# A change to a kernel

A Trainium2 kernel in raw Bass. Each change is traced through the code before it is run; then its result is given, and at the end why.

## The inputs

From the reference program:

~~~python
D_MODEL = 1024
BATCH = 1
SEQ = 512
DEPTH = 2
HEAD_DIM = 64
A_WIDTH = D_MODEL // 2
A_HEADS = A_WIDTH // HEAD_DIM
CHUNK = 128
B_WIDTH = D_MODEL // 2
CONV_WIDTH = 31
IN_WIDTH = 2 * A_WIDTH + 2 * B_WIDTH
ATTN_HEADS = D_MODEL // HEAD_DIM
DILATED_PATTERNS = ((128, 1), (512, 4), (2048, 16))
BLOCK = 128
ROPE_THETA = 10000.0
D_FF = 2816
FFN_CONV_WIDTH = 3
EPS = 1e-6
NEG = -1e30
NSA_Q_HEADS = 6
NSA_KV_HEADS = 2
NSA_HPG = NSA_Q_HEADS // NSA_KV_HEADS
NSA_WIDTH = NSA_Q_HEADS * HEAD_DIM
N_BRANCH = 3
NSA_KV_COLS = N_BRANCH * 2 * NSA_KV_HEADS * HEAD_DIM
CMP_BLOCK = 32
CMP_STRIDE = 16
CMP_HIDDEN = 64
SEL_BLOCK = 64
SEL_TOP_N = 16
WINDOW = 512
FORCE_SCORE = 1.0e4
GLA_HEADS = 6
GLA_DK = 32
GLA_DV = 64
GLA_WIDTH = GLA_HEADS * GLA_DV
GLA_GATE_RANK = 16
GLA_GATE_NORM = 16.0
GLA_CHUNK = 64
POOL_WINDOWS = (2, 4, 8, 16)
POOL_GROUPS = 4
POOL_GROUP = 64
POOL_WIDTH = POOL_GROUPS * POOL_GROUP
MIX_WIDTH = NSA_WIDTH + GLA_WIDTH + POOL_WIDTH
D_FF_2 = 4 * D_MODEL
def setup_inputs(seed=0):
    out = dict(first_inputs(seed))
    for name, value in second_inputs(seed + 1).items():
        if name != "x":
            out[name + "_2"] = value
    return out
def setup_inputs(seed=0):
    import zlib
    import numpy as np
    out = dict(_drawn_inputs(seed))
    spreads = {}
    factors = {'even_norm_g': 2.928,
     'even_b_in': 2.966,
     'even_v_ln_g': 8.0,
     'even_v_ln_b': 8.0,
     'even_b_s': 5.792,
     'even_conv_ln_g': 4.707,
     'even_conv_ln_b': 5.315,
     'odd_norm_g': 8.0,
     'ffn_norm_g': 2.909,
     'ffn_conv_b': 2.888,
     'cmp_pos_2': 22.687,
     'gla_b_gate_2': 8.0,
     'gla_norm_g_2': 23.32,
     'pool_scale_2': 22.406,
     'cmp_w1_2': 2.687}
    for name, (base, spread) in spreads.items():
        noise = np.random.default_rng([zlib.crc32(name.encode()), seed]).standard_normal(out[name].shape)
        drawn = base * np.exp(spread * noise) if base else spread * noise
        out[name] = jnp.asarray(drawn.astype(out[name].dtype))
    for name, factor in factors.items():
        out[name] = (out[name] * factor).astype(out[name].dtype)
    return out
~~~

## The kernel

This version passes the check below. Parts that the changes do not touch are left out, as marked.

~~~python
from contextlib import ExitStack
import numpy as np
import concourse.bass as bass
from concourse import mybir
F32 = mybir.dt.float32
F32R = mybir.dt.float32r
I32 = mybir.dt.int32
ALU = mybir.AluOpType
ACT = mybir.ActivationFunctionType
AX = mybir.AxisListType
P = 128
T = 512
TT = T // P
D = 1024
DC = D // P
HALF = D // 2
HC = HALF // P
TAPS = 31
PAD = TAPS - 1
FF = 2816
FC = FF // P
# ... lines 22 to 24 left out
HD = 64
PAIRS = D // P
NSA_PAIRS = 3
N_CMP = 31
CMP_BLOCK, CMP_STRIDE = 32, 16
GLA_CHUNK = 64
GLA_CHUNKS = T // GLA_CHUNK
DEPTH2 = 2
EPS = 1e-6
# ... lines 34 to 36 left out
SCORE_SCALE = HD ** -0.5
# ... lines 38 to 40 left out
RANK = 16
GLA_DK, GLA_DV = 32, 64
GK = 3 * GLA_DK
POOL_PAD = 16
GATE_ROW = 32
E_IN = 0
E_OUT = E_IN + 16
F_UP = [E_OUT + DC, 0]
F_DOWN = [F_UP[0] + 2 * FC, 0]
O_QKV = F_DOWN[0] + FC
O_OUT = O_QKV + 3 * PAIRS
F_UP[1] = O_OUT + DC
F_DOWN[1] = F_UP[1] + 2 * FC
# ... lines 54 to 65 left out
VEC_AT = {}
VEC_COLS = 0
for _n, _w in VECS:
    VEC_AT[_n] = VEC_COLS
# ... lines 70 to 76 left out
for _n, _w in TABLES:
# ... lines 78 to 81 left out
ADD = {n: 2 * HC + DC * i for i, n in enumerate(f"ln{a}_{l}" for l in range(DEPTH2) for a in (1, 2))}
ORDER = (2, 3, 4, 5, 6, 7, 0, 1)
NORM, _at = {}, 0
for _i, (_n, _w) in enumerate([("even", DC), ("v", HC), ("conv", HC), ("f0", DC), ("odd", DC), ("f1", DC), ("final", DC)]
# ... lines 86 to 91 stand in the diff
def make_tables():
    t = {}
# ... lines 94 to 99 left out
    for base in (0, HD):
# ... lines 101 to 110 left out
    t["cos"] = np.tile(np.cos(ang), (4, 1))
    t["sin"] = np.tile(np.sin(ang), (4, 1))
# ... lines 113 to 128 left out
    last = CMP_STRIDE * np.arange(N_CMP)[None, None, :] + CMP_BLOCK - 1
# ... lines 130 to 132 left out
        rows = slice(HD * (g % 2), HD * (g % 2) + HD)
# ... lines 134 to 138 left out
def program(nc, wstream, xt, vecs, tables, spatial_w, spatial_b, gate_w, pool_w, cmp_w1, cmp_w2, cmp_p, out):
    with ExitStack() as ctx:
        def sb(name, shape, dt=F32, scope=ctx):
            return scope.enter_context(nc.sbuf_tensor(name, shape, dt))
        def sem(name):
            return ctx.enter_context(nc.semaphore(name))
        PS = ctx.enter_context(nc.psum_tensor("PS", [P, 8, T], F32))
        X = sb("X", [P, DC, T])
        HH = sb("HH", [P, DC, T], F32R)
        HL = sb("HL", [P, DC, T], F32R)
        RAW = sb("RAW", [P, 2, D])
        WH = sb("WH", [P, 2, D], F32R)
        WL = sb("WL", [P, 2, D], F32R)
        VEC = sb("VEC", [P, VEC_COLS])
        TAB = sb("TAB", [P, TAB_COLS])
        MU = sb("MU", [P, T])
        VAR = sb("VAR", [P, T])
        RSTD = sb("RSTD", [P, T])
        def vec(name, j=0):
            return VEC[:, VEC_AT[name] + j:VEC_AT[name] + j + 1]
        def tab(name):
            at, w = TAB_AT[name]
            return TAB[:, at:at + w]
        with ExitStack() as even:
            NB = sb("NB", [P, DC, T], scope=even)
            CB = sb("CB", [P, HC, PAD + T], scope=even)
            CONV = sb("CONV", [P, HC, T], scope=even)
            SIG = sb("SIG", [P, T], scope=even)
            U = sb("U", [P, HC, T], scope=even)
            V = sb("V", [P, HC, T], scope=even)
            VTOK = sb("VTOK", [P, TT, HALF], scope=even)
            WS = sb("WS", [P, 2 * HC, P], scope=even)
# ... lines 171 to 176 stand in the diff
            ML = sb("ML", [P, FC, T], F32R, scope=ffn)
# ... lines 178 to 185 stand in the diff
            QR = sb("QR", [P, T], scope=odd)
            KR = sb("KR", [P, T], scope=odd)
            RT = sb("RT", [P, 2, T], scope=odd)
            VT = sb("VT", [P, TT, P], scope=odd)
# ... lines 190 to 196 left out
        with ExitStack() as mixer:
            ZT = sb("ZT", [P, Z_TILES, T], scope=mixer)
# ... lines 199 to 207 left out
            PC = sb("PC", [P, 8, N_CMP], scope=mixer)
# ... lines 209 to 213 left out
            GVTOK = sb("GVTOK", [P, TT, 6 * GLA_DV], scope=mixer)
# ... lines 215 to 217 left out
            GB = sb("GB", [GK, 2, T], scope=mixer)
            DEC = sb("DEC", [GK, 2, GLA_CHUNKS], scope=mixer)
            ST = sb("ST", [GK, 2, GLA_CHUNKS, GLA_DV], scope=mixer)
            AT = sb("AT", [P, 2, T], scope=mixer)
            PU = sb("PU", [P, 2, POOL_PAD + T], scope=mixer)
            PA = sb("PA", [P, POOL_PAD + T], scope=mixer)
            PD = sb("PD", [P, POOL_PAD + T], scope=mixer)
            with ExitStack() as compress:
                W1 = sb("W1", [P, 2, CMP_BLOCK, HD], scope=compress)
                TB = sb("TB", [P, CMP_BLOCK, N_CMP], scope=compress)
# ... lines 228 to 233 left out
        with ExitStack() as ffn2:
            NB2 = sb("NB2", [P, DC, T], scope=ffn2)
# ... lines 236 to 241 left out
        w_lo = sem("w_lo")
        tile_done = sem("tile_done")
        x_loaded = sem("x_loaded")
        c_loaded = sem("c_loaded")
        s_loaded = sem("s_loaded")
        out_stored = sem("out_stored")
        y_done = sem("y_done")
        x_ready = sem("x_ready")
        h_hi = sem("h_hi")
        h_lo = sem("h_lo")
        n_sq = sem("n_sq")
        n_sum = sem("n_sum")
        n_add = sem("n_add")
        n_cent = sem("n_cent")
        n_var = sem("n_var")
        n_std = sem("n_std")
# ... lines 258 to 263 stand in the diff
        e_conv = sem("e_conv")
        e_vaff = sem("e_vaff")
        e_vt = sem("e_vt")
# ... lines 267 to 272 stand in the diff
        f_mid = sem("f_mid")
# ... lines 274 to 279 stand in the diff
        o_hi = sem("o_hi")
        o_lo = sem("o_lo")
# ... lines 282 to 368 left out
        def _(pool):
# ... lines 370 to 373 left out
            for l in range(DEPTH2):
# ... lines 375 to 379 left out
                for n in range(2):
# ... lines 381 to 389 left out
                    for half, win in ((0, PA), (1, PD)):
                        rows = slice(half * HD, (half + 1) * HD)
# ... lines 392 to 404 left out
        def _(act):
            def split_hi(i, c, first=False):
                b = c % 2
                act.wait_ge(w_loaded[b], 16 * (i + c // 2 + 1))
                if not first:
                    act.wait_ge(tile_done, 2 * i + c - 1)
                act.activation(WH[:, b, :], RAW[:, b, :], ACT.Copy).then_inc(w_hi, 1)
            def squares(buf, src, order, ready, base):
                for q, n in enumerate(order):
                    act.wait_ge(ready, base + q + 1)
                    act.activation(buf[:, n, :], src[:, n, :], ACT.Square).then_inc(n_sq, 1)
            def root(inst):
                act.wait_ge(n_var, inst + 1)
                act.activation(VAR[:], VAR[:], ACT.Sqrt).then_inc(n_std, 1)
            def rows_hi(buf, base):
# ... lines 420 to 451 stand in the diff
                act.wait_ge(e_vt, t + 1)
                act.activation(VTOK[:, t, :], PS[:, 4 + t, :], ACT.Copy).then_inc(e_vtok, 1)
            for n in range(HC):
                act.wait_ge(e_y, n + 1)
                act.activation(HH[:, n, :], Y[:, n, :], ACT.Copy).then_inc(h_hi, 1)
# ... lines 457 to 492 stand in the diff
                    for i in range(TT):
                        w = (i + 1) * P
                        act.wait_ge(at_max, 8 * u + 4 * e + i + 1)
                        row = PB[:, e, ROW_AT[i]:ROW_AT[i] + w]
                        act.activation(row, row, ACT.Exp, scale=-1.0, bias=NEGMAX[:, 4 * e + i:4 * e + i + 1],
                                       accum_out=SUM[:, 4 * e + i:4 * e + i + 1]).then_inc(at_exp, 1)
            def keep_pt(u, PT=PT):
# ... lines 500 to 514 stand in the diff
            def heads_out(j):
                act.wait_ge(at_o, j + 1)
                act.activation(OH[:, bass.ds(j, 1), :], PS[:, 2, :], ACT.Copy).then_inc(o_hi, 1)
# ... lines 518 to 527 stand in the diff
                c = 3 * (r + 1)
                split_hi(base + 3 * m, c + 1)
                exps(j)
# ... lines 531 to 540 stand in the diff
                    pair_step(m, r)
            pair_step(PAIRS // 2 - 1, 0)
            exps(PAIRS - 1)
            keep_pt(PAIRS - 1)
            heads_out(PAIRS - 1)
# ... lines 546 to 560 stand in the diff
            def mix_layer(l):
                z0 = L_IN[l]
                def keep(s):
                    split_hi(0, z0 + s + 1)
                    act.wait_ge(tile_done, z0 + s + 1)
                    ps = PS[:, (z0 + s) % 2, :]
                    if s == Z_GATE:
                        ins = act.activation(ZT[:, s, :], ps, ACT.Identity, bias=tab("bias_row"))
                    elif Z_PU <= s < Z_PU + 2:
                        act.wait_ge(m_zero, l + 1)
                        ins = act.activation(PU[:, s - Z_PU, POOL_PAD:], ps, ACT.Copy)
                    else:
                        scale = -SCORE_SCALE if Z_Q <= s < Z_Q + NSA_PAIRS else 1.0
                        ins = act.activation(ZT[:, s, :], ps, ACT.Copy, scale=scale)
                    ins.then_inc(z_kept, 1)
# ... lines 576 to 736 left out
        def _(pe):
            def project(i, c):
                b = c % 2
                pe.wait_ge(w_lo, 2 * i + c + 1)
                for k in range(DC):
                    w = slice(k * P, (k + 1) * P)
                    pe.matmul(PS[:, b, :], WH[:, b, w], HH[:, k, :], start=(k == 0), stop=False)
                    pe.matmul(PS[:, b, :], WH[:, b, w], HL[:, k, :], start=False, stop=False)
                    last = pe.matmul(PS[:, b, :], WL[:, b, w], HH[:, k, :], start=False, stop=(k == DC - 1))
                last.then_inc(tile_done, 1)
# ... lines 747 to 777 stand in the diff
                    sum_rows(NB, range(HC), 3, n_sq, NORM["v"][0], n_sum)
                project(0, s)
            for t in range(TT):
                for n in range(HC):
                    pe.wait_ge(e_vaff, n + 1)
# ... lines 783 to 789 stand in the diff
                    for e in range(2):
                        h = 2 * n + e
# ... lines 792 to 794 left out
            sum_rows(CONV, range(HC), 4, e_conv, HC * TAPS - HC, n_add)
            sum_rows(NB, range(HC), 5, n_sq, NORM["conv"][0], n_sum)
            pe.wait_ge(n_var, NORM["conv"][1] + 1)
            for k in range(DC):
# ... lines 799 to 820 stand in the diff
                        pe.wait_ge(f_mlo, FC * l + 2 * i + b + 1)
                        add_rows(down + i, b, MH[:, bass.ds(k, 1), :], ML[:, bass.ds(k, 1), :], False, False)
                for b in range(2):
                    k = FC - 2 + b
                    pe.wait_ge(f_mlo, FC * l + k + 1)
                    add_rows(down + FC // 2 - 1, b, MH[:, k, :], ML[:, k, :], False, b == 1)
# ... lines 827 to 842 left out
            def values(u, vt, PT=PT):
                for e in range(2):
                    pe.wait_ge(at_ptc, 2 * u + e + 1)
                    for k in range(TT):
# ... lines 847 to 864 stand in the diff
            def pair_scores(j):
                pe.wait_ge(o_rope, 2 * j + 2)
# ... lines 867 to 873 stand in the diff
            pe.wait_ge(o_raw, 1)
            project(base, 2)
            turn_v(0)
            pair_scores(0)
# ... lines 878 to 887 stand in the diff
                swap_k(j + 1)
                project(base + 3 * m, c + 2)
# ... lines 890 to 898 left out
            for k in range(DC):
                pe.wait_ge(o_lo, k + 1)
                if k == 0:
# ... lines 902 to 911 stand in the diff
                    if s == 0:
                        pe.wait_ge(h_lo, H_FILL[f"in{l}"] + DC)
# ... lines 914 to 1184 left out
        def _(dve):
            def split_lo(i, c):
                b = c % 2
                dve.wait_ge(w_hi, 2 * i + c + 1)
                dve.tensor_tensor(WL[:, b, :], RAW[:, b, :], WH[:, b, :].bitcast(F32), ALU.subtract).then_inc(w_lo, 1)
            def mean(bank, width, ready, count):
                dve.wait_ge(ready, count)
                dve.tensor_scalar(MU[:], PS[:, bank, :], 1.0 / width, None, ALU.mult)
                dve.drain()
# ... lines 1194 to 1205 stand in the diff
                    if n < DC:
                        dve.scalar_tensor_tensor(buf[:, n, :], src[:, n, :], vec(gain, n), RSTD[:], ALU.mult, ALU.mult)\
                           .then_inc(n_row, 1)
                    if n:
                        low(buf, n - 1, fill)
# ... lines 1211 to 1220 stand in the diff
                        dve.tensor_tensor(X[:, n, :], X[:, n, :], PS[:, n, :], ALU.add).then_inc(x_ready, 1)
# ... lines 1222 to 1236 stand in the diff
                    side, k = divmod(q, TAPS)
                    if k == 0:
                        dve.wait_ge(e_glu, 2 * side + 2)
                    for n in (2 * side, 2 * side + 1):
                        src = CB[:, n, k:k + T]
                        w = vec("even_conv_w", n * TAPS + k)
                        if k == 0:
                            ins = dve.tensor_scalar(CONV[:, n, :], src, w, vec("even_conv_b", n), ALU.mult, ALU.add)
                        else:
                            dve.wait_ge(e_conv, 2 * q + n % 2 - 1)
# ... lines 1247 to 1267 stand in the diff
            for n in range(HC + 1):
                if n < HC:
                    dve.wait_ge(e_mix, n + 1)
                    dve.tensor_tensor(MIX[:, n % 2, :].rearrange("p (a b) -> p a b", a=TT),
                                      PS[:, n, :].rearrange("p (a b) -> p a b", a=TT),
                                      BS[:, n:n + 1, :].to_broadcast([P, TT, P]), ALU.add)
                    dve.drain()
                    dve.tensor_tensor(Y[:, n, :], MIX[:, n % 2, :], U[:, n, :], ALU.mult).then_inc(e_y, 1)
                if n:
# ... lines 1277 to 1320 stand in the diff
                    dve.memset(SUM[:, 4 * e:4 * e + 4], 0.0)
                    for i in range(TT):
                        w = (i + 1) * P
                        row = slice(ROW_AT[i], ROW_AT[i] + w)
                        dve.tensor_tensor_reduce(PB[:, e, row], head_banks(e)[:, row], tab(mask)[:, T - w:T], 1.0, 3.0e38,
                                                 ALU.add, ALU.min, NEGMAX[:, 4 * e + i:4 * e + i + 1]).then_inc(at_max, 1)
            def divide(u, gates=None, PB=PB, SUM=SUM, RCP=RCP):
                for e in range(2):
                    dve.wait_ge(at_exp, 8 * u + 4 * e + 4)
                    dve.reciprocal(RCP[:, 4 * e:4 * e + 4], SUM[:, 4 * e:4 * e + 4])
                    dve.drain()
                    if gates is not None:
                        dve.tensor_tensor(RCP[:, 4 * e:4 * e + 4], RCP[:, 4 * e:4 * e + 4], gates(e), ALU.mult)
                        dve.drain()
                    for i in range(TT):
# ... lines 1336 to 1362 stand in the diff
                split_lo(base + 3 * m, c + 1)
                maxima(j, "dilated")
                divide(j)
                split_lo(base + 3 * m, c + 2)
# ... lines 1367 to 1372 stand in the diff
            pair_step(PAIRS // 2 - 1, 0)
            maxima(PAIRS - 1, "dilated")
            divide(PAIRS - 1)
# ... lines 1376 to 1388 stand in the diff
                    if n < DC:
                        dve.scalar_tensor_tensor(NB2[:, n, :], X[:, n, :], vec(gain, n), RSTD[:], ALU.mult, ALU.mult)\
                           .then_inc(n_row, 1)
                    if n and fill is not None:
                        low(X, n - 1, fill)
            def mix_layer(l):
# ... lines 1395 to 1399 left out
                def gate_logs():
                    dve.wait_ge(g_soft, l + 1)
                    ls = LS[:].rearrange("p (a b) c -> p a (b c)", a=2)
                    dve.scalar_tensor_tensor(ls, PS[:, 2:4, 0:4 * GK], 0.0, ls, ALU.min, ALU.subtract).then_inc(g_ls, 1)
                def chunked(x):
                    return x.rearrange("p a (c t) -> p a c t", t=GLA_CHUNK)
                def from_end():
                    dve.wait_ge(g_grow, l + 1)
                    for a in range(2):
                        bc = chunked(BC[:])[:, a]
                        ends = bc[:, :, GLA_CHUNK - 1:GLA_CHUNK].to_broadcast([GK, GLA_CHUNKS, GLA_CHUNK])
                        ins = dve.tensor_tensor(chunked(GB[:])[:, a], ends, bc, ALU.subtract)
# ... lines 1412 to 1460 left out
                def gate(b, jj, e):
                    return GT[:, :, 3 * (NSA_PAIRS * e + jj) + b]
# ... lines 1463 to 1664 left out
        first = np.concatenate([rank, none[:, :GATE_ROW - RANK], gates, none[:, :P - GATE_ROW - gates.shape[1]]], 1)
# ... lines 1666 to 1671 left out
        up, down = _by_columns(a["w_up_2"][l]), a["w_down_2"][l]
# ... lines 1673 to 1680 left out
        taps = np.concatenate([a["ffn_conv_w"][l], a["ffn_conv_b"][l][None]], 0)
# ... lines 1682 to 1718 left out
~~~

## The check

Each version is built for the chip and then run in the instruction-level simulator with its race detector on. The run must end, and the outputs must be finite and agree with the reference within bounds. A version can fail by a data race, a semaphore race, a deadlock, NaN or inf, wrong values, a read of memory that it has not written, or a refusal by the build. The simulator fills memory that was never written with NaN and refuses most reads of bytes that still belong to an earlier tile.

## Change 1, to the kernel above

~~~diff
--- before.py
+++ after.py
@@ -86,6 +86,10 @@
                               + [(f"ln{a}_{l}", DC) for l in range(DEPTH2) for a in (1, 2)]):
     NORM[_n] = (_at, _i)
     _at += _w
+ROWS, _at = {}, 0
+for _n, _w in [("v", HC), ("conv", HC), ("final", DC)] + [(f"ln{a}_{l}", DC) for l in range(DEPTH2) for a in (1, 2)]:
+    ROWS[_n] = _at
+    _at += _w
 H_FILL = {n: DC * i for i, n in enumerate(
     ["even", "even_out", "f0", "odd", "f1"] + [f"{a}{l}" for l in range(DEPTH2) for a in ("in", "out", "up")])}
 XR = {n: DC * i for i, n in enumerate(["f0", "odd", "f1", "final"] + [f"{a}{l}" for l in range(DEPTH2) for a in ("ln1_", "half", "ln2_")])}
@@ -171,6 +175,8 @@
             BS = sb("BS", [P, HC, P], scope=even)
             MIX = sb("MIX", [P, 2, T], scope=even)
             Y = sb("Y", [P, DC, T], scope=even)
+            ZE = sb("ZE", [P, 2, T], scope=even)
+            RSTDV = sb("RSTDV", [P, T], scope=even)
         with ExitStack() as ffn:
             NBF = sb("NBF", [P, DC, T], scope=ffn)
             MH = sb("MH", [P, FC, T], F32R, scope=ffn)
@@ -178,8 +184,10 @@
         ACCS = NBF[:, 0:2, :]
         SG = NBF[:, 2, :]
         MID = NBF[:, 3, :]
+        ZF = NBF[:, 4:6, :]
         with ExitStack() as odd:
             NBO = sb("NBO", [P, DC, T], scope=odd)
+            COSR, SINR = NBO[:, 0, :], NBO[:, 1, :]
             QRAW = sb("QRAW", [P, T], scope=odd)
             KRAW = sb("KRAW", [P, T], scope=odd)
             VRAW = sb("VRAW", [P, T], scope=odd)
@@ -258,6 +266,7 @@
         n_row = sem("n_row")
         e_pad = sem("e_pad")
         e_mask = sem("e_mask")
+        e_z = sem("e_z")
         e_sig = sem("e_sig")
         e_glu = sem("e_glu")
         e_gelu = sem("e_gelu")
@@ -267,6 +276,7 @@
         e_vtok = sem("e_vtok")
         e_mix = sem("e_mix")
         e_y = sem("e_y")
+        f_z = sem("f_z")
         f_acc = sem("f_acc")
         f_conv = sem("f_conv")
         f_silu = sem("f_silu")
@@ -274,6 +284,7 @@
         f_mhi = sem("f_mhi")
         f_mlo = sem("f_mlo")
         o_raw = sem("o_raw")
+        o_v = sem("o_v")
         o_perm = sem("o_perm")
         o_rope = sem("o_rope")
         o_vt = sem("o_vt")
@@ -420,32 +431,36 @@
                 for n in range(DC):
                     act.wait_ge(n_row, base + n + 1)
                     act.activation(HH[:, n, :], buf[:, n, :], ACT.Copy).then_inc(h_hi, 1)
+            def fill_scaled(buf, gain, ready, counts):
+                for n in range(DC):
+                    act.wait_ge(ready, counts[n])
+                    act.activation(HH[:, n, :], X[:, n, :], ACT.Identity, scale=vec(gain, n)).then_inc(h_hi, 1)
+                    act.activation(buf[:, n, :], X[:, n, :], ACT.Square).then_inc(n_sq, 1)
             split_hi(0, 0, first=True)
-            act.wait_ge(x_loaded, 32)
-            for n in ORDER:
-                act.activation(NB[:, n, :], X[:, n, :], ACT.Square).then_inc(n_sq, 1)
+            split_hi(0, 1, first=True)
+            act.wait_ge(c_loaded, 16)
+            fill_scaled(NB, "even_norm_g", x_loaded, [16] * (DC // 2) + [32] * (DC // 2))
             root(NORM["even"][1])
-            rows_hi(NB, NORM["even"][0])
             for j in range(HC):
-                split_hi(0, 2 * j + 1, first=(j == 0))
                 split_hi(0, 2 * j + 2)
-                act.wait_ge(tile_done, 2 * j + 2)
+                split_hi(0, 2 * j + 3)
+                act.wait_ge(e_z, 2 * j + 2)
                 if j:
                     act.wait_ge(e_glu, j)
-                act.activation(SIG[:], PS[:, 1, :], ACT.Sigmoid, bias=vec("even_b_in", 12 + j)).then_inc(e_sig, 1)
+                act.activation(SIG[:], ZE[:, 1, :], ACT.Sigmoid, bias=vec("even_b_in", 12 + j)).then_inc(e_sig, 1)
             for j in range(2 * HC):
                 s = 2 * HC + j
-                split_hi(0, s + 1)
+                split_hi(0, s + 2)
                 if j == 6:
                     root(NORM["v"][1])
-                act.wait_ge(tile_done, s + 1)
+                act.wait_ge(e_z, s + 1)
                 dst = V[:, j, :] if j < HC else U[:, j - HC, :]
-                act.activation(dst, PS[:, s % 2, :], ACT.Gelu_apprx_tanh,
+                act.activation(dst, ZE[:, s % 2, :], ACT.Gelu_apprx_tanh,
                                bias=vec("even_b_in", 4 + j if j < HC else j - HC)).then_inc(e_gelu, 1)
                 if j == 5:
                     squares(NB, V, range(HC), n_cent, 0)
             for n in range(HC):
-                act.wait_ge(n_row, NORM["v"][0] + n + 1)
+                act.wait_ge(n_row, ROWS["v"] + n + 1)
                 act.activation(V[:, n, :], NB[:, n, :], ACT.Identity, scale=vec("even_v_ln_g", n),
                                bias=vec("even_v_ln_b", n)).then_inc(e_vaff, 1)
             for t in range(TT):
@@ -457,36 +472,49 @@
             squares(NB, CONV, range(HC), n_cent, HC)
             root(NORM["conv"][1])
             for n in range(HC):
-                act.wait_ge(n_row, NORM["conv"][0] + n + 1)
+                act.wait_ge(n_row, ROWS["conv"] + n + 1)
                 act.activation(Y[:, HC + n, :], NB[:, n, :], ACT.Silu, scale=vec("even_conv_ln_g", n),
                                bias=vec("even_conv_ln_b", n))
                 act.drain()
                 act.activation(HH[:, HC + n, :], Y[:, HC + n, :], ACT.Copy).then_inc(h_hi, 1)
-            for k in range(DC):
-                split_hi(0, E_OUT + k + 1)
+            for k in range(2, DC + 1):
+                split_hi(0, E_OUT + k)
             def conv_ffn(l):
-                base = F_UP[l]
-                squares(NBF, X, ORDER, x_ready, XR[f"f{l}"])
+                base = F_UP[l] // 2
+                cv = f"ffn_conv{l}"
+                fill_scaled(NBF, f"ffn_norm_g{l}", x_ready, range(XR[f"f{l}"] + 1, XR[f"f{l}"] + DC + 1))
+                split_hi(base, 1)
                 root(NORM[f"f{l}"][1])
-                rows_hi(NBF, NORM[f"f{l}"][0])
-                cv = f"ffn_conv{l}"
-                def pair(i):
-                    w = VEC[:, bass.ds(VEC_AT[cv] + 8 * i, 8)]
-                    for b in range(2):
-                        split_hi(base // 2 + i, b + 1)
-                        act.wait_ge(tile_done, base + 2 * i + b + 1)
-                        act.activation(ACCS[:, b, :], PS[:, b, :], ACT.Identity, scale=w[:, 4 * b + 2:4 * b + 3],
-                                       bias=w[:, 4 * b + 3:4 * b + 4]).then_inc(f_acc, 1)
+                def last_tap(i, b, first=False):
+                    if b == 0 and not first:
+                        act.wait_ge(f_silu, FC * l + i)
+                    w = VEC[:, bass.ds(VEC_AT[cv] + 8 * i + 4 * b, 4)]
+                    act.wait_ge(f_z, 2 * FC * l + 2 * i + b + 1)
+                    act.activation(ACCS[:, b, :], ZF[:, b, :], ACT.Identity, scale=w[:, 2:3], bias=w[:, 3:4]).then_inc(f_acc, 1)
+                def gate(i):
                     act.wait_ge(f_conv, 2 * FC * l + 2 * i + 1)
                     act.activation(SG[:], ACCS[:, 0, :], ACT.Silu).then_inc(f_silu, 1)
+                def high(i):
                     act.wait_ge(f_mid, FC * l + i + 1)
                     act.activation(MH[:, bass.ds(i, 1), :], MID[:], ACT.Copy).then_inc(f_mhi, 1)
-                act.wait_ge(h_lo, H_FILL[f"f{l}"] + DC)
-                with act.Fori(0, FC) as i:
-                    pair(i)
-                with act.Fori(0, FC // 2) as i:
+                split_hi(base, 2)
+                last_tap(0, 0, first=True)
+                split_hi(base, 3)
+                last_tap(0, 1)
+                gate(0)
+                with act.Fori(1, FC) as i:
+                    split_hi(base + i, 2)
+                    last_tap(i, 0)
+                    high(i - 1)
+                    split_hi(base + i, 3)
+                    last_tap(i, 1)
+                    gate(i)
+                high(FC - 1)
+                down = F_DOWN[l] // 2
+                with act.Fori(1, FC // 2) as i:
                     for b in range(2):
-                        split_hi(F_DOWN[l] // 2 + i, b + 1)
+                        split_hi(down + i, b)
+                split_hi(down + FC // 2, 0)
             conv_ffn(0)
             def exps(u, PB=PB, NEGMAX=NEGMAX, SUM=SUM):
                 for e in range(2):
@@ -500,15 +528,13 @@
                 for e in range(2):
                     act.wait_ge(at_pt, 2 * u + e + 1)
                     act.activation(PT[:, e, :], head_banks(e)[:, 0:1280], ACT.Copy).then_inc(at_ptc, 1)
-            squares(NBO, X, ORDER, x_ready, XR["odd"])
-            root(NORM["odd"][1])
-            rows_hi(NBO, NORM["odd"][0])
+            fill_scaled(NBO, "odd_norm_g", x_ready, range(XR["odd"] + 1, XR["odd"] + DC + 1))
             def raw_q(m, c, b):
                 act.wait_ge(tile_done, O_QKV + 6 * m + c + 1)
                 act.activation(QRAW[:], PS[:, b, :], ACT.Copy, scale=-SCORE_SCALE).then_inc(o_raw, 1)
-            def raw(dst, m, c, b):
+            def raw_k(m, c, b):
                 act.wait_ge(tile_done, O_QKV + 6 * m + c + 1)
-                act.activation(dst[:], PS[:, b, :], ACT.Copy).then_inc(o_raw, 1)
+                act.activation(KRAW[:], PS[:, b, :], ACT.Copy).then_inc(o_raw, 1)
             def keep_vt(j):
                 act.wait_ge(o_perm, 3 * j + 3)
                 act.activation(VT[:], PS[:, 7, :].rearrange("p (a b) -> p a b", a=TT), ACT.Copy).then_inc(o_vt, 1)
@@ -518,10 +544,10 @@
             base = O_QKV // 2
             split_hi(base, 1)
             raw_q(0, 0, 0)
+            root(NORM["odd"][1])
             split_hi(base, 2)
-            raw(KRAW, 0, 1, 1)
+            raw_k(0, 1, 1)
             split_hi(base, 3)
-            raw(VRAW, 0, 2, 0)
             keep_vt(0)
             def pair_step(m, r):
                 j = 2 * m + r
@@ -531,10 +557,9 @@
                 raw_q(m, c, c % 2)
                 keep_pt(j)
                 split_hi(base + 3 * m, c + 2)
-                raw(KRAW, m, c + 1, (c + 1) % 2)
+                raw_k(m, c + 1, (c + 1) % 2)
                 heads_out(j)
                 split_hi(base + 3 * m, c + 3)
-                raw(VRAW, m, c + 2, c % 2)
                 keep_vt(j + 1)
             with act.Fori(0, PAIRS // 2 - 1) as m:
                 for r in range(2):
@@ -546,15 +571,15 @@
             for k in range(DC):
                 split_hi(0, O_OUT + k + 1)
             conv_ffn(1)
-            squares(NBF, X, ORDER, x_ready, XR["final"])
+            squares(NBF, X, range(DC), x_ready, XR["final"])
             root(NORM["final"][1])
-            rows_hi(X, NORM["final"][0])
+            rows_hi(X, ROWS["final"])
             def layer_norm(nm, fill):
-                squares(NB2, X, ORDER, n_cent, ADD[nm])
+                squares(NB2, X, range(DC), n_cent, ADD[nm])
                 root(NORM[nm][1])
                 bias = nm.replace("_", "_b")
                 for n in range(DC):
-                    act.wait_ge(n_row, NORM[nm][0] + n + 1)
+                    act.wait_ge(n_row, ROWS[nm] + n + 1)
                     act.activation(X[:, n, :], NB2[:, n, :], ACT.Identity, bias=vec(bias, n)).then_inc(x_new, 1)
                     if fill is not None:
                         act.activation(HH[:, n, :], NB2[:, n, :], ACT.Identity, bias=vec(bias, n)).then_inc(h_hi, 1)
@@ -747,31 +772,41 @@
             def add_rows(i, c, rh, rl, first, final, frees=None):
                 b = c % 2
                 pe.wait_ge(w_lo, 2 * i + c + 1)
-                for n in ORDER:
+                for n in ORDER if first else range(DC):
                     if frees and n in frees:
                         pe.wait_ge(*frees[n])
                     w = slice(n * P, (n + 1) * P)
                     pe.matmul(PS[:, n, :], WH[:, b, w], rh, start=first, stop=False)
                     pe.matmul(PS[:, n, :], WH[:, b, w], rl, start=False, stop=False)
                     last = pe.matmul(PS[:, n, :], WL[:, b, w], rh, start=False, stop=final)
-                    if final and n != ORDER[-1]:
+                    if final and n != DC - 1:
                         last.then_inc(y_done, 1)
                 last.then_inc(tile_done, 1)
-            def sum_rows(buf, order, bank, ready, base, done):
+            def sum_rows(buf, order, bank, ready, base, done, free=0):
                 for q, n in enumerate(order):
-                    pe.wait_ge(ready, base + q + 1)
+                    pe.wait_ge(ready, base + max(q, free) + 1)
                     pe.matmul(PS[:, bank, :], tab("ones"), buf[:, n, :], start=(q == 0),
                               stop=(q == len(order) - 1)).then_inc(done, 1)
+            def first_tile(i, buf, nm, fill):
+                pe.wait_ge(w_lo, 2 * i + 1)
+                for k in range(DC + 2):
+                    if k < DC:
+                        w = slice(k * P, (k + 1) * P)
+                        pe.wait_ge(h_lo, fill + k + 1)
+                        pe.matmul(PS[:, 0, :], WH[:, 0, w], HH[:, k, :], start=(k == 0), stop=False)
+                        pe.matmul(PS[:, 0, :], WH[:, 0, w], HL[:, k, :], start=False, stop=False)
+                        last = pe.matmul(PS[:, 0, :], WL[:, 0, w], HH[:, k, :], start=False, stop=(k == DC - 1))
+                        if k == DC - 1:
+                            last.then_inc(tile_done, 1)
+                    if k >= 2:
+                        n = k - 2
+                        pe.wait_ge(n_sq, NORM[nm][0] + n + 1)
+                        pe.matmul(PS[:, 2, :], tab("ones"), buf[:, n, :], start=(n == 0), stop=(n == DC - 1)).then_inc(n_sum, 1)
             pe.wait_ge(c_loaded, 32)
-            sum_rows(NB, ORDER, 2, n_sq, 0, n_sum)
-            pe.wait_ge(h_lo, DC)
-            for s in range(16):
-                if 2 <= s <= 8 and s % 2 == 0:
-                    pe.wait_ge(e_glu, s // 2)
-                elif 3 <= s <= 9:
-                    pe.wait_ge(e_sig, s // 2)
-                elif s >= 10:
-                    pe.wait_ge(e_gelu, s - 9)
+            first_tile(0, NB, "even", H_FILL["even"])
+            for s in range(1, 16):
+                if s >= 2:
+                    pe.wait_ge(e_z, s - 1)
                 if s == 12:
                     sum_rows(V, range(HC), 2, e_gelu, 0, n_add)
                 if s == 14:
@@ -783,7 +818,7 @@
                     last = pe.transpose(PS[:, 4 + t, n * P:(n + 1) * P], V[:, n, t * P:(t + 1) * P], tab("identity"))
                 last.then_inc(e_vt, 1)
             pe.wait_ge(e_mask, 1)
-            pe.wait_ge(e_gelu, 2 * HC)
+            pe.wait_ge(e_z, 16)
             for n in range(HC):
                 for t in range(TT):
                     pe.wait_ge(e_vtok, t + 1)
@@ -799,22 +834,19 @@
                 pe.wait_ge(h_lo, H_FILL["even_out"] + k + 1)
                 add_rows(0, E_OUT + k, HH[:, k, :], HL[:, k, :], k == 0, k == DC - 1)
             def conv_ffn(l):
-                sum_rows(NBF, ORDER, 2, n_sq, NORM[f"f{l}"][0], n_sum)
-                pe.wait_ge(h_lo, H_FILL[f"f{l}"] + DC)
-                pe.wait_ge(x_ready, XR[f"f{l}"] + DC)
                 base = F_UP[l] // 2
-                for b in range(2):
-                    project(base, b)
+                first_tile(base, NBF, f"f{l}", H_FILL[f"f{l}"])
+                project(base, 1)
                 with pe.Fori(1, FC) as i:
                     for b in range(2):
-                        pe.wait_ge(f_conv, 2 * FC * l + 2 * i + b - 1)
+                        pe.wait_ge(f_z, 2 * FC * l + 2 * i + b - 1)
                         project(base + i, b)
                 down = F_DOWN[l] // 2
                 done = 2 * FC * (l + 1)
                 for b in range(2):
                     pe.wait_ge(f_mlo, FC * l + b + 1)
                     add_rows(down, b, MH[:, b, :], ML[:, b, :], b == 0, False,
-                             {0: (f_conv, done - 1), 1: (f_conv, done)} if b == 0 else None)
+                             {0: (f_z, done - 1), 1: (f_z, done)} if b == 0 else None)
                 with pe.Fori(1, FC // 2 - 1) as i:
                     for b in range(2):
                         k = 2 * i + b
@@ -847,18 +879,15 @@
                         last = pe.matmul(PS[e * HD:(e + 1) * HD, 2, k * P:T], vt[:, k, e * HD:(e + 1) * HD],
                                          PT[:, e, COL_AT[k]:COL_AT[k] + (TT - k) * P], start=(k == 0), stop=(k == TT - 1))
                 last.then_inc(at_o, 1)
-            sum_rows(NBO, ORDER, 2, n_sq, NORM["odd"][0], n_sum)
-            pe.wait_ge(h_lo, H_FILL["odd"] + DC)
-            pe.wait_ge(x_ready, XR["odd"] + DC)
             base = O_QKV // 2
             def swap_q(j):
-                pe.wait_ge(o_raw, 3 * j + 1)
+                pe.wait_ge(o_raw, 2 * j + 1)
                 pe.matmul(PS[:, 5, :], tab("swap"), QRAW[:], start=True, stop=True).then_inc(o_perm, 1)
             def swap_k(j):
-                pe.wait_ge(o_raw, 3 * j + 2)
+                pe.wait_ge(o_raw, 2 * j + 2)
                 pe.matmul(PS[:, 6, :], tab("swap"), KRAW[:], start=True, stop=True).then_inc(o_perm, 1)
             def turn_v(j):
-                pe.wait_ge(o_raw, 3 * j + 3)
+                pe.wait_ge(o_v, j + 1)
                 for t in range(TT):
                     last = pe.transpose(PS[:, 7, t * P:(t + 1) * P], VRAW[:, t * P:(t + 1) * P], tab("identity"))
                 last.then_inc(o_perm, 1)
@@ -867,7 +896,7 @@
                 scores(0, QR, KR)
                 pe.wait_ge(o_vt, j + 1)
                 scores(1, QR, KR)
-            project(base, 0)
+            first_tile(base, NBO, "odd", H_FILL["odd"])
             project(base, 1)
             swap_q(0)
             swap_k(0)
@@ -878,10 +907,10 @@
             def pair_step(m, r):
                 j = 2 * m + r
                 c = 3 * (r + 1)
-                pe.wait_ge(o_raw, 3 * j + 2)
+                pe.wait_ge(o_raw, 2 * j + 2)
                 project(base + 3 * m, c)
                 turn_p(j)
-                pe.wait_ge(o_raw, 3 * j + 3)
+                pe.wait_ge(o_v, j + 1)
                 project(base + 3 * m, c + 1)
                 values(j, VT)
                 swap_q(j + 1)
@@ -902,10 +931,10 @@
                     pe.wait_ge(o_lo, DC)
                 add_rows(0, O_OUT + k, OH[:, k, :], OL[:, k, :], k == 0, k == DC - 1)
             conv_ffn(1)
-            sum_rows(NBF, ORDER, 2, n_sq, NORM["final"][0], n_sum)
+            sum_rows(NBF, range(DC), 2, n_sq, NORM["final"][0], n_sum, free=2)
             def layer_norm(nm):
-                sum_rows(X, ORDER, 2, x_ready, XR[nm], n_add)
-                sum_rows(NB2, ORDER, 3, n_sq, NORM[nm][0], n_sum)
+                sum_rows(X, range(DC), 2, x_ready, XR[nm], n_add, free=2)
+                sum_rows(NB2, range(DC), 3, n_sq, NORM[nm][0], n_sum)
             def mix_layer(l):
                 z0 = L_IN[l]
                 def tile(s):
@@ -1194,12 +1223,14 @@
             def centre(buf, order):
                 for n in order:
                     dve.tensor_tensor(buf[:, n, :], buf[:, n, :], MU[:], ALU.subtract).then_inc(n_cent, 1)
-            def spread(bank, width, eps, nm, chunks):
+            def spread(bank, width, eps, nm, chunks, meanwhile=None, rstd=RSTD):
                 base, inst = NORM[nm]
                 dve.wait_ge(n_sum, base + chunks)
                 dve.tensor_scalar(VAR[:], PS[:, bank, :], 1.0 / width, eps, ALU.mult, ALU.add).then_inc(n_var, 1)
+                if meanwhile:
+                    meanwhile()
                 dve.wait_ge(n_std, inst + 1)
-                dve.reciprocal(RSTD[:], VAR[:])
+                dve.reciprocal(rstd[:], VAR[:])
                 dve.drain()
             def rows(buf, src, gain, fill):
                 for n in range(DC + 1):
@@ -1211,10 +1242,14 @@
             def low(buf, n, fill):
                 dve.wait_ge(h_hi, fill + n + 1)
                 dve.tensor_tensor(HL[:, n, :], buf[:, n, :], HH[:, n, :].bitcast(F32), ALU.subtract).then_inc(h_lo, 1)
-            def add_out(out_no, last_slot, scale=None):
-                for q, n in enumerate(ORDER):
-                    if q < DC - 1:
-                        dve.wait_ge(y_done, (DC - 1) * out_no + q + 1)
+            def low_scaled(n, gain, fill):
+                dve.wait_ge(h_hi, fill + n + 1)
+                dve.scalar_tensor_tensor(HL[:, n, :], X[:, n, :], vec(gain, n), HH[:, n, :].bitcast(F32), ALU.mult,
+                                         ALU.subtract).then_inc(h_lo, 1)
+            def add_out(out_no, last_slot, scale=None, gain=None, fill=None):
+                for n in range(DC):
+                    if n < DC - 1:
+                        dve.wait_ge(y_done, (DC - 1) * out_no + n + 1)
                     else:
                         dve.wait_ge(tile_done, last_slot + 1)
                     if scale is None:
@@ -1222,15 +1257,27 @@
                     else:
                         dve.scalar_tensor_tensor(X[:, n, :], X[:, n, :], scale, PS[:, n, :], ALU.mult, ALU.add)\
                            .then_inc(x_ready, 1)
+                    if gain and n:
+                        low_scaled(n - 1, gain, fill)
+                if gain:
+                    low_scaled(DC - 1, gain, fill)
             split_lo(0, 0)
-            dve.wait_ge(c_loaded, 32)
+            split_lo(0, 1)
+            for n in range(DC):
+                low_scaled(n, "even_norm_g", H_FILL["even"])
             spread(2, D, EPS, "even", DC)
-            rows(NB, X, "even_norm_g", H_FILL["even"])
+            def normed(s):
+                dve.wait_ge(tile_done, s + 1)
+                if s >= 10:
+                    dve.wait_ge(e_gelu, s - 9)
+                elif s >= 2:
+                    dve.wait_ge(e_glu, s // 2)
+                dve.tensor_tensor(ZE[:, s % 2, :], PS[:, s % 2, :], RSTD[:], ALU.mult).then_inc(e_z, 1)
             def glu(j):
                 dve.wait_ge(e_sig, j + 1)
                 if j == 0:
                     dve.wait_ge(e_pad, 1)
-                dve.scalar_tensor_tensor(CB[:, j, PAD:], PS[:, 0, :], vec("even_b_in", 8 + j), SIG[:], ALU.add, ALU.mult)\
+                dve.scalar_tensor_tensor(CB[:, j, PAD:], ZE[:, 0, :], vec("even_b_in", 8 + j), SIG[:], ALU.add, ALU.mult)\
                    .then_inc(e_glu, 1)
             def conv_taps(first, last):
                 for q in range(first, last):
@@ -1247,21 +1294,23 @@
                             ins = dve.scalar_tensor_tensor(CONV[:, n, :], src, w, CONV[:, n, :], ALU.mult, ALU.add)
                         ins.then_inc(e_conv, 1)
             for s in range(4):
-                split_lo(0, s + 1)
+                normed(s)
+                split_lo(0, s + 2)
                 if s % 2:
                     glu(s // 2)
             for s in range(4, 16):
-                split_lo(0, s + 1)
+                normed(s)
+                split_lo(0, s + 2)
                 if s in (5, 7):
                     glu(s // 2)
                 if s == 12:
                     mean(2, HALF, n_add, HC)
                     centre(V, range(HC))
                 if s == 14:
-                    spread(3, HALF, EPS, "v", HC)
+                    spread(3, HALF, EPS, "v", HC, rstd=RSTDV)
                 if s == 15:
                     for n in range(HC):
-                        dve.tensor_tensor(NB[:, n, :], V[:, n, :], RSTD[:], ALU.mult).then_inc(n_row, 1)
+                        dve.tensor_tensor(NB[:, n, :], V[:, n, :], RSTDV[:], ALU.mult).then_inc(n_row, 1)
                 conv_taps(5 * (s - 4), 5 * (s - 3))
             conv_taps(60, 2 * TAPS)
             dve.wait_ge(s_loaded, 32)
@@ -1277,44 +1326,68 @@
                     low(Y, n - 1, H_FILL["even_out"])
             mean(4, HALF, n_add, 2 * HC)
             centre(CONV, range(HC))
-            spread(5, HALF, EPS, "conv", HC)
+            spread(5, HALF, EPS, "conv", HC, rstd=RSTDV)
             for n in range(HC):
-                dve.tensor_tensor(NB[:, n, :], CONV[:, n, :], RSTD[:], ALU.mult).then_inc(n_row, 1)
+                dve.tensor_tensor(NB[:, n, :], CONV[:, n, :], RSTDV[:], ALU.mult).then_inc(n_row, 1)
             for n in range(HC, DC):
                 low(Y, n, H_FILL["even_out"])
-            for k in range(DC):
-                split_lo(0, E_OUT + k + 1)
-            add_out(0, E_OUT + DC - 1)
-            def conv_ffn(l, out_no):
-                spread(2, D, EPS, f"f{l}", DC)
-                rows(NBF, X, f"ffn_norm_g{l}", H_FILL[f"f{l}"])
+            for k in range(2, DC + 1):
+                split_lo(0, E_OUT + k)
+            add_out(0, E_OUT + DC - 1, gain="ffn_norm_g0", fill=H_FILL["f0"])
+            def conv_ffn(l, out_no, gain, fill):
                 base = F_UP[l] // 2
                 cv = f"ffn_conv{l}"
-                def pair(i):
-                    w = VEC[:, bass.ds(VEC_AT[cv] + 8 * i, 8)]
-                    for b in range(2):
-                        split_lo(base + i, b + 1)
-                        dve.wait_ge(f_acc, 2 * FC * l + 2 * i + b + 1)
-                        for back in (1, 2):
-                            acc = ACCS[:, b, back:T]
-                            ins = dve.scalar_tensor_tensor(acc, PS[:, b, 0:T - back], w[:, 4 * b + 2 - back:4 * b + 3 - back],
-                                                           acc, ALU.mult, ALU.add)
-                            if back == 1:
-                                dve.drain()
-                        ins.then_inc(f_conv, 1)
+                split_lo(base, 1)
+                spread(2, D, EPS, f"f{l}", DC)
+                def normed(i, b, first=False):
+                    if not first:
+                        dve.wait_ge(f_conv, 2 * FC * l + 2 * i + b - 1)
+                    dve.wait_ge(tile_done, 2 * (base + i) + b + 1)
+                    dve.tensor_tensor(ZF[:, b, :], PS[:, b, :], RSTD[:], ALU.mult).then_inc(f_z, 1)
+                def taps(i, b):
+                    w = VEC[:, bass.ds(VEC_AT[cv] + 8 * i + 4 * b, 4)]
+                    dve.wait_ge(f_acc, 2 * FC * l + 2 * i + b + 1)
+                    for back in (1, 2):
+                        acc = ACCS[:, b, back:T]
+                        ins = dve.scalar_tensor_tensor(acc, ZF[:, b, 0:T - back], w[:, 2 - back:3 - back], acc, ALU.mult, ALU.add)
+                        if back == 1:
+                            dve.drain()
+                    ins.then_inc(f_conv, 1)
+                def gated(i, first=False):
+                    if not first:
+                        dve.wait_ge(f_mlo, FC * l + i)
                     dve.wait_ge(f_conv, 2 * FC * l + 2 * i + 2)
                     dve.wait_ge(f_silu, FC * l + i + 1)
                     dve.tensor_tensor(MID[:], SG[:], ACCS[:, 1, :], ALU.mult).then_inc(f_mid, 1)
+                def gated_low(i):
                     dve.wait_ge(f_mhi, FC * l + i + 1)
                     dve.tensor_tensor(ML[:, bass.ds(i, 1), :], MID[:], MH[:, bass.ds(i, 1), :].bitcast(F32), ALU.subtract)\
                        .then_inc(f_mlo, 1)
-                with dve.Fori(0, FC) as i:
+                for b in range(2):
+                    normed(0, b, first=True)
+                    split_lo(base, b + 2)
+                    taps(0, b)
+                def pair(i, first=False):
+                    normed(i, 0)
+                    split_lo(base + i, 2)
+                    gated(i - 1, first)
+                    taps(i, 0)
+                    normed(i, 1)
+                    split_lo(base + i, 3)
+                    taps(i, 1)
+                    gated_low(i - 1)
+                pair(1, first=True)
+                with dve.Fori(2, FC) as i:
                     pair(i)
-                with dve.Fori(0, FC // 2) as i:
+                gated(FC - 1)
+                gated_low(FC - 1)
+                down = F_DOWN[l] // 2
+                with dve.Fori(1, FC // 2) as i:
                     for b in range(2):
-                        split_lo(F_DOWN[l] // 2 + i, b + 1)
-                add_out(out_no, F_DOWN[l] + FC - 1)
-            conv_ffn(0, 1)
+                        split_lo(down + i, b)
+                split_lo(down + FC // 2, 0)
+                add_out(out_no, F_DOWN[l] + FC - 1, gain=gain, fill=fill)
+            conv_ffn(0, 1, "odd_norm_g", H_FILL["odd"])
             def maxima(u, mask, PB=PB, NEGMAX=NEGMAX, SUM=SUM):
                 for e in range(2):
                     dve.wait_ge(at_s, 2 * u + e + 1)
@@ -1336,27 +1409,32 @@
                         row = PB[:, e, ROW_AT[i]:ROW_AT[i] + (i + 1) * P]
                         ins = dve.tensor_scalar(row, row, RCP[:, 4 * e + i:4 * e + i + 1], None, ALU.mult)
                     ins.then_inc(at_p, 1)
-            spread(2, D, EPS, "odd", DC)
-            rows(NBO, X, "odd_norm_g", H_FILL["odd"])
             base = O_QKV // 2
-            def rope(dst, src, bank, side, cos, sin):
-                dve.tensor_tensor(dst, src, tab(cos), ALU.mult)
-                dve.tensor_tensor(RT[:, side, :], PS[:, bank, :], tab(sin), ALU.mult)
+            def rope(dst, src, bank, side):
+                dve.tensor_tensor(dst, src, COSR, ALU.mult)
+                dve.tensor_tensor(RT[:, side, :], PS[:, bank, :], SINR, ALU.mult)
                 dve.drain()
                 return dve.tensor_tensor(dst, dst, RT[:, side, :], ALU.add)
             def ropes(j):
                 dve.wait_ge(o_perm, 3 * j + 1)
-                rope(QR[:], QRAW[:], 5, 0, "cos", "sin").then_inc(o_rope, 1)
+                rope(QR[:], QRAW[:], 5, 0).then_inc(o_rope, 1)
                 dve.wait_ge(o_perm, 3 * j + 2)
-                rope(KR[:], KRAW[:], 6, 1, "cos", "sin").then_inc(o_rope, 1)
+                rope(KR[:], KRAW[:], 6, 1).then_inc(o_rope, 1)
+            def normed_v(m, c, b):
+                dve.wait_ge(tile_done, O_QKV + 6 * m + c + 1)
+                dve.tensor_tensor(VRAW[:], PS[:, b, :], RSTD[:], ALU.mult).then_inc(o_v, 1)
             def heads_low(j):
                 dve.wait_ge(o_hi, j + 1)
                 dve.tensor_tensor(OL[:, bass.ds(j, 1), :], PS[:, 2, :], OH[:, bass.ds(j, 1), :].bitcast(F32), ALU.subtract)\
                    .then_inc(o_lo, 1)
             split_lo(base, 1)
-            split_lo(base, 2)
+            spread(2, D, EPS, "odd", DC, lambda: split_lo(base, 2))
+            dve.tensor_tensor(COSR, tab("cos"), RSTD[:], ALU.mult)
+            dve.tensor_tensor(SINR, tab("sin"), RSTD[:], ALU.mult)
+            dve.drain()
             ropes(0)
             split_lo(base, 3)
+            normed_v(0, 2, 0)
             def pair_step(m, r):
                 j = 2 * m + r
                 c = 3 * (r + 1)
@@ -1367,6 +1445,7 @@
                 heads_low(j)
                 ropes(j + 1)
                 split_lo(base + 3 * m, c + 3)
+                normed_v(m, c + 2, c % 2)
             with dve.Fori(0, PAIRS // 2 - 1) as m:
                 for r in range(2):
                     pair_step(m, r)
@@ -1376,13 +1455,13 @@
             heads_low(PAIRS - 1)
             for k in range(DC):
                 split_lo(0, O_OUT + k + 1)
-            add_out(2, O_OUT + DC - 1)
-            conv_ffn(1, 3)
+            add_out(2, O_OUT + DC - 1, gain="ffn_norm_g1", fill=H_FILL["f1"])
+            conv_ffn(1, 3, None, None)
             spread(2, D, EPS, "final", DC)
             rows(X, X, "final_norm_g", H_FILL["in0"])
             def layer_norm(nm, fill):
                 mean(2, D, n_add, ADD[nm] + DC)
-                centre(X, ORDER)
+                centre(X, range(DC))
                 spread(3, D, LN_EPS, nm, DC)
                 gain = nm.replace("_", "_g")
                 for n in range(DC + 1):
~~~

### Trace

1. Hunks in order.
- ROWS is added: v 0, conv 4, final 8, ln from 16.
- SBUF gains ZE (4 KiB) and RSTDV (2 KiB) in `even`. ZF aliases NBF 4:6 and COSR/SINR alias NBO 0 and 1.
- New semaphores are e_z, f_z and o_v.
- ACT: `fill_scaled` makes HH from X times the gain and squares X. It adds waits on `c_loaded` 16 and `x_loaded` 16/32. Weight splits run one slot earlier, and the ffn loop is skewed.
- PE: `first_tile` interleaves bank 0 with the sums in bank 2. `sum_rows` gets `free`, and bank waits move to e_z and f_z.
- DVE: `low_scaled`, `normed`, RSTDV, a skewed ffn, `normed_v`, and RSTD folded into COSR/SINR. Orders become `range(DC)`.

2. Space. `even` totals 86,496 bytes plus 6,144, which is 92,640. `ffn` holds NBF 16 KiB plus MH and ML at 44 KiB each, which is 106,496. The scopes are entered in turn, so the new tiles stay below an existing peak.

3. Even start, ACT. `split_hi(0,0)` and `split_hi(0,1)` are both first. Next come `act.wait_ge(c_loaded, 16)` and `fill_scaled(NB, "even_norm_g", x_loaded, [16] * (DC // 2) + [32] * (DC // 2))`. The old code waited only for the full counts, `x_loaded` 32 and `c_loaded` 32. PE still waits for `c_loaded` 32. With 16 per DMA, each semaphore collects two DMAs, and the new waits stop at half. Does 16 name the first DMA? The Trainium skill's DMA page says that each of up to 16 engines posts its own +1. It says that completion is not FIFO per issuing engine, and that two DMAs in flight on one semaphore can fill each other's count. Then 16 can be reached with part of the first half of X, or part of VEC, still missing. An issuer that waits between the two DMAs would close this. The issuing lines (282 to 368) are left out and the diff does not touch them. Such a wait had no use while all printed readers waited for 32. This stays open as a strong suspicion.

4. Later readers of X and VEC. DVE's `low_scaled` waits h_hi, so it inherits ACT's order, good or bad. PE has `c_loaded` 32 before tab("ones").

5. Even projections. Slot 0: `first_tile` takes w_lo 1 and h_lo 1..8; sums take n_sq 1..8. DVE `normed(0)` takes tile_done 1 and gives e_z 1. `split_lo(0,2)` needs w_hi 3, and ACT's `split_hi(0,2)` needs tile_done 1. At s=1, e_z becomes 2, ACT makes SIG, and glu(0) waits e_sig 1. Is glu's read of ZE[0] on DVE ordered behind DVE's own write? ACT's SIG waits e_z 2, so e_sig carries that order. At s=3, ZE[1] is overwritten after e_glu 1, which follows e_sig 1.

6. Middle and end. At s=12, PE sums V on e_gelu 4, which needs e_z 12 from `normed(11)`; that is available. At s=14, ACT j=6 does split_hi 16 (tile_done 15) and then root v. DVE does normed(14), split_lo 16 and spread, so there is no cycle. RSTD must survive for normed(15), and `rstd=RSTDV` keeps it. At s=15, split_lo reaches slot 17. E_OUT then splits slots 18 to 24, and 24 is F_UP[0]. No slot is missed or split twice.

7. PE's `e_gelu` 8 before the mix became `e_z` 16. DVE reads U later; is Gelu's write of U ordered? e_mix needs e_vtok 4, which ACT posts behind the Gelus in its FIFO. PSUM banks 0 and 1 are free at e_z 16; banks 2 and 3 were read by mean and spread at s=12 and 14, before that.

8. Output into the next fill. The last `add_rows` runs n=0..7, and y_done counts seven. `add_out` adds chunk n and then runs low_scaled(n-1), which needs h_hi n; ACT needs x_ready n. No cycle. PE still reads HH[:,7] during the final slot. HH[:,7] is rewritten at x_ready 8, behind `tile_done`. Bank 2 in first_tile is written after h_lo fill+3, which follows the addition of chunk 3, so PS[:,2] has been read. For final and ln, `free=2` demands the third ready count, with the same effect.

9. ffn l=0: base 12. `split_hi(12,1)` is slot 25, tile_done 24. normed(0,0) takes tile_done 25. ACT's split of slot 26 needs tile_done 25, then last_tap takes f_z 1. Trip i=1: PE has f_z 1, `normed(1,0)` takes tile_done 27 and f_conv 1, ACT's last_tap takes f_silu 1, and gated(0) takes f_conv 2 and f_silu 1. high(0) takes f_mid 1, and last_tap(1,1) overwrites ACCS[1] behind it. gated_low(0) takes f_mhi 1. At i=21 the splits reach F_DOWN slots 0 and 1. The down loop covers 2..21 and then 22, which is the next section's first. `frees` uses f_z 43 and 44; both arrive. ZF shares NBF 4:6, whose squares PE finished before n_sum let spread pass.

10. odd: base 45. ACT runs raw_q, root, then split_hi 2. DVE posts n_var before `meanwhile` needs w_hi 93, so root is not blocked. COSR and SINR overwrite summed squares, and drains surround them. RSTD lies along tokens, so it commutes with the partition swap. o_raw now counts two per pair: project c waits 2j+2 and c+1 waits o_v j+1, and bank parity alternates correctly (c=3: banks 1,0,1; c=6: banks 0,1,0). turn_v takes o_v j+1. Whether hidden lines 190 to 196 alias NBO is not printed.

11. Counts and values. n_row now has only v, conv, final and ln producers, matching ROWS. Scaling after the projection precedes each bias, Gelu and conv tap. HL takes the same product that HH rounds. The new vector operands include at most one PSUM tensor per instruction.

12. Weighing. The rewired loops close by hand in counts, banks and slots. What does not close is step 3: half-count waits on semaphores fed by two DMAs, met at the kernel's start. If both DMAs are in flight, increments of either can satisfy the 16, which is a semaphore race ahead of any wrong data. A hidden wait between the loads, or a checker that orders DMAs of one queue, would let it pass. The forecast is a semaphore race on x_loaded or c_loaded.

Verdict before the run: it fails with a semaphore race (chance of passing: 42 in 100).

### Result

The version passed the check.

## Why change 1 passed

A near version failed with a data race:

~~~text
RaceCondition: Single-core race (core 0)
WRITE(ZE) without proper synchronization with prior op READ(ZE) which is DVE instruction #17, but this WRITE is only synchronized with DVE instructions through #15.
Prior Instruction I-8863 : DVE TensorScalarPtr wait:S[e_pad]>=1 out=[dt.float32@CB_set+30:[[2168, 128], [1, 512]]] in=[dt.float32@ZE_set:[[1024, 128], [1, 512]], dt.float32@VEC_set+16:[[626, 128], [1, 1]], dt.float32@SIG_set:[[512, 128], [1, 512]]] op0=AluOpType.add reverse0=False op1=AluOpType.mult reverse1=False apply_transpose=False is_tensor_scalar_addr=False is_scalar_tensor_tensor=True is_tensor_tensor_scan=False negate_second_output=False  update:S[e_glu]++1
[cut]
~~~

From that version to this one (the hunks that bear on the fault; 11 others are left out):

~~~diff
--- before.py
+++ after.py
@@ -1268,4 +1271,6 @@
                 if s >= 10:
                     dve.wait_ge(e_gelu, s - 9)
+                elif s >= 2:
+                    dve.wait_ge(e_glu, s // 2)
                 dve.tensor_tensor(ZE[:, s % 2, :], PS[:, s % 2, :], RSTD[:], ALU.mult).then_inc(e_z, 1)
             def glu(j):
~~~

The easiest place to break is the reuse of ZE, which DVE both writes and reads. `glu(0)` reads `ZE[:, 0, :]`, and shortly afterwards `normed(2)` writes the same bytes. The line that orders them is `dve.wait_ge(e_glu, s // 2)` under `elif s >= 2`. At s=2 it asks for 1, which only `glu(0)` gives. At s=4 it asks for 2, from `glu(1)` at s=3; at s=6 for 3, and at s=8 for 4. Each is posted earlier in DVE's own program, so none can block. From s=10, `e_gelu` takes over.

The near version lacked that `elif`. Its message names I-8863, a read of ZE with `e_pad` and an output at `CB_set+30`, which is `glu(0)`. The unnamed write is likely `normed(2)`, the next write of that half. Its wait on `tile_done` 3 rests on PE's `e_z` 1 and `w_lo` 3, neither of which covers `glu(0)`.

The deciding rule comes from the message: program order on DVE does not count as synchronisation for an overwrite. The Trainium skill's VectorE page measures same-engine read-after-write. `rstd=RSTDV` separately keeps RSTD for `normed(15)`.

The trace in hindsight. Steps 3 and 12 went wrong. Step 3 read `fill_scaled(NB, "even_norm_g", x_loaded, [16] * (DC // 2) + [32] * (DC // 2))` correctly and cited a sound DMA rule. It then inferred the absence of an ordering wait from "had no use", and step 12 ranked that as the fault. The printed code proves neither two loads in flight nor a mixed count, so it supported no semaphore race. The simulator reported none; that settles nothing about the chip.

Step 5 asked about `glu` reading after `normed` and about ZE[1] at s=3, but skipped the tight reuse of ZE[0] at s=2. Setting `glu(0)` beside `normed(2)` would have shown why the added `e_glu` wait matters. Step 9 listed `f_silu` and `f_conv` without saying which overwrites they guard, and never visited MID's reuse behind `f_mlo`. The space sums and slot numbers recount correctly. The passing run shows no second fault.

To carry over. When a matmul result is first copied into a two-slot SBUF buffer that the same engine also reads, pair each slot's last read with its next write and find a completion wait for it, same engine included. A suspicion that needs unprinted lines should not outrank what the printed waits close.
